# A change to a kernel

A Trainium2 kernel in raw Bass. Each change is traced through the code before it is run; then its result is given, and at the end why.

## The inputs

From the reference program:

~~~python
D_MODEL = 1024
BATCH = 1
SEQ = 512
DEPTH = 1
DEC_BATCH = 8
DEC_SEQ = 1
PAST_LEN = 4096
PAGE_SIZE = 128
HEAD_DIM = 64
ATTN_SCALE = HEAD_DIM ** -0.5
N_HEADS_A = 8
WIDTH_A = N_HEADS_A * HEAD_DIM
SB_BIAS_HI = -5.0
SB_BIAS_LO = -8.0
DILATED_GROUPS = ((128, 1), (512, 4), (2048, 16))
N_GROUPS_B = len(DILATED_GROUPS)
HEADS_PER_GROUP_B = 4
N_HEADS_B = N_GROUPS_B * HEADS_PER_GROUP_B
WIDTH_B = N_HEADS_B * HEAD_DIM
WIDTH_B_OUT = HEADS_PER_GROUP_B * HEAD_DIM
IN_WIDTH = 3 * WIDTH_A + 3 * WIDTH_B + 2 * D_MODEL
Q_BLOCK = 128
N_EXPERT_GROUPS = 4
EXPERTS_PER_GROUP = 8
N_EXPERTS = N_EXPERT_GROUPS * EXPERTS_PER_GROUP
D_EXPERT = 512
TOP_K_INNER = 2
RMS_EPS = 1e-6
kernel_name = "hybrid_stickbreak_dilated_hmoe_step"
~~~

The reference program's inputs, by name, type and shape:

~~~text
x_prompt: float32 [1, 512, 1024]
x_sample: float32 [8, 1, 1024]
cache_k_a: float32 [1, 320, 128, 8, 64]
cache_v_a: float32 [1, 320, 128, 8, 64]
page_table: int32 [8, 32]
cache_kv_b0: float32 [1, 8, 128, 2, 4, 64]
cache_kv_b1: float32 [1, 8, 512, 2, 4, 64]
cache_kv_b2: float32 [1, 8, 2048, 2, 4, 64]
g_attn: float32 [1, 1024]
w_in: float32 [1, 1024, 5888]
b_sb: float32 [1, 8]
w_br_a: float32 [1, 512, 1024]
w_br_b: float32 [1, 256, 1024]
w_o: float32 [1, 1024, 1024]
g_ffn: float32 [1, 1024]
w_group: float32 [1, 1024, 4]
b_group: float32 [1, 4]
w_expert: float32 [1, 1024, 32]
b_expert: float32 [1, 32]
w_gate_e: float32 [1, 32, 1024, 512]
w_up_e: float32 [1, 32, 1024, 512]
w_down_e: float32 [1, 32, 512, 1024]
g_final: float32 [1024]
~~~

## The kernel

This version passes the check below. Parts that the changes do not touch are left out, as marked.

~~~python
from contextlib import ExitStack
import numpy as np
import concourse.bass as bass
from concourse import mybir
F32 = mybir.dt.float32
F32R = mybir.dt.float32r
I32 = mybir.dt.int32
U32 = mybir.dt.uint32
ALU = mybir.AluOpType
ACT = mybir.ActivationFunctionType
AX = mybir.AxisListType.X
P = 128
D = 1024
KC = D // P
SEQ = 512
NB = SEQ // P
DEC = 8
TOK = SEQ + DEC
HD = 64
HA = 8
WA = HA * HD
SLOTS_B = 4
GROUPS = ((128, 1), (512, 4), (2048, 16))
NG = len(GROUPS)
HB = NG * SLOTS_B
WB = HB * HD
WBO = SLOTS_B * HD
# ... lines 28 to 33 left out
TILES = (3 * WA + 3 * WB) // P
GATE_TILES = 2 * D // P
QK_TILES = 2 * (WA + WB) // P
# ... lines 37 to 39 left out
EXPERTS = 32
E_GROUPS = 4
E_PER = EXPERTS // E_GROUPS
FF = 512
FC = FF // P
# ... lines 45 to 51 stand in the diff
OPEN = 1
NBLK = NB + 1
SLOPES = [[2.0 ** (-8.0 * (g * SLOTS_B + s + 1) / HB) for s in range(SLOTS_B)] for g in range(NG)]
def constants():
    p = np.arange(P)[:, None]
# ... lines 57 to 60 left out
    parts = {
        "ident": (p == f),
        "later_eq": (p >= f),
        "before": (p < f),
# ... lines 65 to 68 left out
        "ones": np.ones((P, P)),
        "own_head": (np.arange(WA)[None, :] // HD == p % HA),
        "iota": np.broadcast_to(np.arange(SLOT)[None, :], (P, SLOT)),
        "steps": np.broadcast_to(SLOT * (np.arange(TOK // SLOT)[None, :] + 1), (P, TOK // SLOT)),
        "pair0": (2 * t + 1) * (t < TOK),
        "pair1": (2 * t + 2) * (t < TOK),
        "token": (t + 1) * (t < TOK),
        "real": (t < TOK),
# ... lines 77 to 81 left out
        "row_bias": np.concatenate([-np.array(SLOPES[g])[None, :] * d * (P - p)
                                    for g, (_, d) in enumerate(GROUPS)], axis=1),
        "own_slot": (np.arange(WBO)[None, :] // HD == p % SLOTS_B),
# ... lines 85 to 95 left out
class Chain:
    def __init__(self, eng, sem):
        self.eng, self.sem, self.base, self.k = eng, sem, 0, 0
    def __call__(self, ins):
        self.k += 1
        ins.then_inc(self.sem, 1)
        self.eng.wait_ge(self.sem, self.base + self.k)
    def enter(self, i, per):
        self.before = self.base + self.k
        self.base, self.k = self.before + i * per, 0
    def leave(self, per, trips):
        assert self.k == per, (self.k, per)
        self.base, self.k = self.before + per * trips, 0
class Kernel:
    def __init__(self, nc, ctx, io, at):
        self.nc, self.ctx, self.io, self.at, self.sems = nc, ctx, io, at, []
    def sb(self, name, shape, dt=F32, ctx=None):
        return (ctx or self.ctx).enter_context(self.nc.sbuf_tensor(name, shape, dt))
    def ps(self, name, shape, ctx):
        return ctx.enter_context(self.nc.psum_tensor(name, shape, F32))
    def sem(self, name, ctx):
        sem = ctx.enter_context(self.nc.semaphore(name))
        self.sems.append(sem)
        return sem
    def pool_sem(self, name):
        return self.ctx.enter_context(self.nc.semaphore(name))
# ... lines 122 to 124 left out
    def const(self, name, rows=P):
        a, b = self.at[name]
        first, second = self.at["rel"][0], self.at["row_bias"][0]
        if b <= first:
            return self.consts[0:rows, a:b]
        if b <= second:
            return self.tables_b[0:rows, a - first:b - first]
        return self.tables_d[0:rows, a - second:b - second]
# ... lines 133 to 150 left out
def shift_pieces():
    out = []
    for g, (wlen, _) in enumerate(GROUPS):
# ... lines 154 to 158 left out
def shift(k, eng, pieces):
    for g, at, n in pieces:
        r = SHIFT_RUN if n % SHIFT_RUN == 0 else n
        v = lambda ap: ap.rearrange("b (n r) e -> n b (r e)", r=r)
        eng.dma_start(v(k.io[f"o_kvs{g}"][:, at:at + n, :]),
# ... lines 164 to 171 left out
def wa_of(k):
    return k.qk[:, 0:2 * WA // P, :].rearrange("p c n -> p (c n)")[:, 0:WA // P * D].rearrange("p (c n) -> p c n", n=D)
def wb_of(k):
    return k.scores[:].rearrange("p b h n -> p (b h n)").rearrange("p (c n) -> p c n", n=D)
def gate_of(k, a, b):
    flat = k.ring[:].rearrange("p s n -> p (s n)")
    at = (RING - GATES_FIRST) * ROWS_K * WA if b <= EARLY_TILES else -EARLY_TILES * 2 * TOK
    return flat[:, at + a * 2 * TOK:at + b * 2 * TOK].rearrange("p (c k n) -> p c k n", k=2, n=TOK)
def load_gates(k, sp, part):
    for what in range(2):
        a, b = ((0, EARLY_TILES), (EARLY_TILES, KC))[part]
        sp.dma_start(gate_of(k, a, b)[:, :, what], k.io["gates"].rearrange("p (k c) n -> p k c n", k=2)[:, what, a:b])\
            .then_inc(k.gates_in[part], 16)
def kv_b(k, b, g):
    i = b % (DEC // 2) * NG + g
    return k.qk[:, 2 * WA // P + 2 * (i // 2) + b // (DEC // 2), i % 2 * WBO:(i % 2 + 1) * WBO]
def load_samples_b(k, eng, what, samples, sem):
    for b in samples:
        for g, (_, d) in enumerate(GROUPS):
            eng.dma_start(kv_b(k, b, g), k.io[f"cache_kv_b{g}"][0, b].rearrange(
                "(n d) k h e -> n d k (h e)", d=d)[:, 0, what, :]).then_inc(sem, 16)
def prepare(k):
    nc = k.nc
    with ExitStack() as ctx:
        x = k.v_rows[:].rearrange("p b n -> p (b n)").rearrange("p (b n) -> p b n", n=D)
        junk = k.oT[:].rearrange("p c n -> p (c n)")[:, 0:D]
# ... lines 198 to 213 left out
        with nc.Block() as block:
# ... lines 215 to 242 left out
            def _(dve):
# ... lines 244 to 251 left out
                for b in range(NBLK):
                    r = rows_of(b)
                    dve.wait_ge(turned, b + 1)
                    dve.tensor_tensor(k.hT[:, :, b * P:b * P + r], tr[:, b % 2, :, 0:r],
                                      k.g_attn[:].unsqueeze(2).to_broadcast([P, KC, r]),
# ... lines 257 to 259 left out
                link(dve.tensor_tensor(page_f[:], page_f[:], k.const("page_of").unsqueeze(1).to_broadcast(
# ... lines 261 to 276 left out
def project(k):
    nc = k.nc
    H = TOK // 2
    N = TILES + GATE_TILES
    A = DEC * HA
    HEADS = (("q", 0, 4), ("k", 4, 8), ("v", 8, 12), ("q", 12, 18), ("k", 18, 24), ("v", 24, 30), ("gate", 30, N))
    kind = [what for what, a, b in HEADS for _ in range(a, b)]
    qk_at = {t: n for n, t in enumerate(t for t in range(N) if kind[t] in "qk")}
    with ExitStack() as ctx:
        w, w_in = k.w, k.w_in
        stage = k.sb("stage", [P, 2, TOK], ctx=ctx)
        krows = k.oT[:].rearrange("p c n -> p (c n)")[:, 0:NB * WB].rearrange("p (b n) -> p b n", b=NB)
        qrep = k.sb("q_rep", [P, DEC, WA], ctx=ctx)
# ... lines 290 to 292 left out
        rp = k.ps("rep_ps", [P, 512], ctx)
        flat = qrep[:].rearrange("p b n -> p (b n)")
        wt, run = flat[:, 0:A * PAGES], flat[:, A * PAGES:].rearrange("p (a r) -> p a r", r=ROWS_K)
        flat = k.oT[:].rearrange("p c n -> p (c n)")
# ... lines 297 to 307 left out
        def rows_at(t):
            if kind[t] == "k":
                return krows[:, :, (t - 4 if t < 8 else t - 18) * P:][:, :, 0:P]
            return k.v_rows[:, :, (t - 8 if t < 12 else t - 24 + WA // P) * P:][:, :, 0:P]
        def tile_of(t):
            return k.qk[:, qk_at[t], :] if t in qk_at else stage[:, t % 2, :]
        with nc.Block() as block:
            @block.sync
            def _(sp):
# ... lines 317 to 319 left out
                for m in range(2, N // 2):
# ... lines 321 to 324 left out
                    if m == 6:
                        sp.wait_ge(s["laid"], 8)
                        sp.dma_start(io["o_ka"].rearrange("(b p) n -> p b n", p=P), krows[:, :, 0:WA])\
                            .then_inc(k_out, 16)
                    if m == 8:
                        sp.wait_ge(s["laid"], 12)
                        sp.dma_start(io["o_va"].rearrange("(b p) n -> p b n", p=P), k.v_rows[:, :, 0:WA])\
                            .then_inc(v_out, 16)
                    if m == 14:
                        sp.wait_ge(s["laid"], 24)
                        for g in range(NG):
                            keep = min(GROUPS[g][0], SEQ) // P
                            sp.dma_start(io[f"o_kvp{g}"][:, 0:WBO].rearrange("(b p) n -> p b n", p=P),
                                         krows[:, NB - keep:NB, g * WBO:(g + 1) * WBO]).then_inc(k_out, 16)
                    if m == 17:
                        sp.wait_ge(s["laid"], 30)
                        for g in range(NG):
                            keep = min(GROUPS[g][0], SEQ) // P
                            sp.dma_start(io[f"o_kvp{g}"][:, WBO:2 * WBO].rearrange("(b p) n -> p b n", p=P),
                                         k.v_rows[:, NB - keep:NB, WA + g * WBO:WA + (g + 1) * WBO])\
                                .then_inc(v_out, 16)
                        sp.dma_start(io["o_kas"], k.samp[0:DEC, WA:2 * WA]).then_inc(k_out, 16)
                        sp.dma_start(io["o_vas"], k.samp[0:DEC, 2 * WA:3 * WA]).then_inc(v_out, 16)
                        for g, (wlen, _) in enumerate(GROUPS):
                            for c, sem in ((0, k_out), (1, v_out)):
                                at = 3 * WA + (1 + c) * WB + g * WBO
                                sp.dma_start(io[f"o_kvs{g}"][:, wlen - 1, c * WBO:(c + 1) * WBO],
                                             k.samp[0:DEC, at:at + WBO]).then_inc(sem, 16)
# ... lines 353 to 361 left out
            def _(pe):
                def turn(t):
# ... lines 364 to 370 left out
                    pe.transpose(ts[0:DEC, 0:P], tile_of(t)[:, SEQ:TOK],
                                 k.const("ident")).then_inc(s["turned"], 1)
                def later_keys():
                    pe.wait_ge(s["rep_laid"], DEC)
                    pe.wait_ge(s["totals"], 1)
                    pe.matmul(rp[:], k.const("later"), run[:, :, ROWS_K - 1], start=True, stop=False)
                    pe.matmul(rp[:], k.const("ones"), rest.rearrange("p a g -> p (a g)"), start=False,
                              stop=True).then_inc(s["later"], 1)
                for t in range(N):
# ... lines 380 to 386 left out
                    for half in range(2):
                        for c in range(KC):
                            last = pe.matmul(pp[:, j, half, 0:H], w[:, m % 2, c, j * P:(j + 1) * P],
                                             k.hT[:, c, half * H:(half + 1) * H], start=(c == 0), stop=(c == KC - 1))
# ... lines 391 to 393 left out
                    if 4 <= t < 4 + DEC:
# ... lines 395 to 399 left out
                        pe.matmul(rp[:], k.const("ident", DEC)[:, b:b + 1].to_broadcast([DEC, P]),
                                  k.samp[0:DEC, 0:WA], start=True, stop=True).then_inc(s["rep"], 1)
            @block.scalar
            def _(act):
                def keep(t):
# ... lines 405 to 412 left out
                    if kind[t] == "gate":
                        act.wait_ge(s["kept"], t + 1)
                        act.dma_start(io["gates"][:, t - TILES, :], stage[:, t % 2, :]).then_inc(gate_out[t % 2], 16)
# ... lines 416 to 423 left out
                for t in range(N):
# ... lines 425 to 427 left out
                    if 4 <= t < 4 + DEC:
                        b = t - 4
                        act.wait_ge(s["rep"], b + 1)
                        act.activation(qrep[:, b, :], rp[:], ACT.Copy).then_inc(s["rep_laid"], 1)
                    if t == N - 5:
# ... lines 433 to 435 left out
                        act.activation(wt, wt, ACT.Ln, bias=k.const("ones")[:, 0:1]).then_inc(s["logged"], 1)
# ... lines 437 to 488 left out
def attend(k):
# ... lines 490 to 515 left out
    with ExitStack() as ctx:
# ... lines 517 to 545 left out
        def used_all(eng, b):
            n = N_GROUPS + b * GROUPS_K + GROUPS_K - 1
            eng.wait_ge(k.ring_used[n % RING], n // RING + 1)
        with nc.Block() as block:
# ... lines 550 to 573 left out
            def _(pe):
# ... lines 575 to 623 left out
                def score_b(n, g):
# ... lines 625 to 628 left out
                    for i in range(2):
                        slot = 2 * j + i
# ... lines 631 to 645 left out
                def mix(n, lot):
                    if n < 0 or lot >= len(lots(n)):
                        return
                    j, qb = PAIRS[n]
                    if lot == 0:
                        if n + 2 < HA:
                            pe.wait_ge(s["z_kept"], n + 3)
                        else:
                            pe.wait_ge(s["less"], HA)
                        if n:
                            pe.wait_ge(s["y_kept"], n)
                    pe.wait_ge(s["laid"], lots_before[n] + lot + 1)
                    bl = blocks_of(qb)
                    for c, blk in enumerate(lots(n)[lot]):
                        g, kb = bl[blk]
                        for i in range(2):
                            at = WA + g * WBO + (2 * j + i) * HD
                            last = pe.matmul(mp[i * HD:(i + 1) * HD, :], k.v_rows[:, kb, at:at + HD],
                                             pt[:, (lots_before[n] + lot) % PT, c, i, :], start=(blk == 0),
                                             stop=(blk == len(bl) - 1))
                    last.then_inc(s["mixed"], 1)
# ... lines 667 to 715 left out
            def _(dve):
                def first(h):
# ... lines 718 to 728 left out
                        last = dve.tensor_tensor(soft[:, d], soft[:, d], k.const("before"), ALU.mult)
# ... lines 730 to 795 left out
            def _(act):
# ... lines 797 to 801 left out
                def softplus(h):
# ... lines 803 to 805 left out
                    act.activation(soft[:], soft[:], ACT.Ln, bias=k.const("ones")[:, 0:1]).then_inc(s["logged"], 1)
# ... lines 807 to 809 left out
                def keep_out(i):
                    act.wait_ge(s["o_made"], i + 1)
                    act.activation(k.oT[:, i, 0:SEQ], op[:], ACT.Copy).then_inc(s["o_kept"], 1)
                def keep_columns(b):
                    act.wait_ge(s["col_made"], b + 1)
                    act.activation(k.oT[:, 0:WA // P, SEQ + b], vp[:, 0:WA // P], ACT.Copy).then_inc(s["col_kept"], 1)
# ... lines 816 to 832 left out
                def keep_y(n):
                    j, qb = PAIRS[n]
                    act.wait_ge(s["mixed"], lots_before[n + 1])
                    act.activation(k.oT[:, WA // P + j, qb * P:(qb + 1) * P], mp, ACT.Copy).then_inc(s["y_kept"], 1)
# ... lines 837 to 864 left out
def merge(k):
    nc = k.nc
    BS = DEC * SLOTS_B
# ... lines 868 to 872 left out
    with ExitStack() as ctx:
# ... lines 874 to 900 left out
        ps = k.ps("mg_ps", [P, 8, 512], ctx)
# ... lines 902 to 908 left out
        with nc.Block() as block:
# ... lines 910 to 930 left out
            def _(pe):
                def replicate(b):
                    if b:
                        pe.wait_ge(s["rep_used"], b)
                    for c in range(2):
                        last = pe.matmul(ps[:, 6 + c, 0:HW], k.const("ident", DEC)[:, b:b + 1].to_broadcast([DEC, P]),
                                         k.samp[0:DEC, Q0 + c * HW:Q0 + (c + 1) * HW], start=True, stop=True)
                    last.then_inc(s["rep"], 1)
                def tile(t):
# ... lines 940 to 942 left out
                    for h in range(2):
                        for c in range(CA):
                            last = pe.matmul(ps[:, 2 * (t % 2) + h, 0:H], wa[:, c, n:n + P],
                                             k.oT[:, c, h * H:(h + 1) * H], start=(c == 0), stop=(c == CA - 1))
# ... lines 947 to 951 left out
                    for c in range(CB):
                        last = pe.matmul(ps[:, 4 + t % 2, :], wb[:, c, n:n + P], k.oT[:, CA + c, 0:SEQ],
# ... lines 954 to 983 left out
                def score_rows():
# ... lines 985 to 988 left out
                    for g in range(NG):
                        last = pe.matmul(ps[0:BS, 7, g:g + 1], dn[:, g].rearrange("p b s -> p (b s)"),
                                         k.const("ones", DEC)[:, 0:1], start=True, stop=True)
# ... lines 992 to 1000 left out
                def values():
                    pe.wait_ge(s["laid"], 1)
                    pe.wait_ge(s["values_in"], 16 * DEC * NG)
                    for g in range(NG):
                        pe.matmul(ps[0:BS, 6, 0:WBO], pn[:, g, :], k.samp[0:DEC, V0 + g * WBO:V0 + (g + 1) * WBO],
                                  start=(g == 0), stop=False)
                    for b0 in range(0, DEC, 4):
                        for g in range(NG):
                            for q in range(4):
                                last = pe.matmul(ps[q * BS:(q + 1) * BS, 6, 0:WBO], alone[:, b0 + q, g, :],
# ... lines 1011 to 1019 left out
                def samples_b():
                    pe.wait_ge(s["cols_kept"], 1)
                    for t in range(KC):
                        for c in range(CB):
                            last = pe.matmul(ps[:, 5, t * DEC:(t + 1) * DEC], wb[:, c, t * P:(t + 1) * P],
                                             k.oT[:, CA + c, SEQ:TOK], start=(c == 0), stop=(c == CB - 1))
# ... lines 1026 to 1062 left out
            def _(act):
# ... lines 1064 to 1073 left out
                def place(b):
                    r = rows_of(b)
                    act.wait_ge(s["h_turned"], b + 1)
                    act.activation(hT[:, :, b * P:b * P + r], ps[:, 2:4, :].rearrange("p a (c n) -> p (a c) n", n=P)[
                        :, :, 0:r], ACT.Copy).then_inc(s["placed"], 1)
# ... lines 1079 to 1085 left out
                place(0)
                place(1)
                norm(2)
                act.wait_ge(s["cols"], 1)
                act.activation(k.oT[:, CA:CA + CB, SEQ:TOK], ps[:, 7, 0:CB * DEC].rearrange("p (c b) -> p c b", b=DEC),
                               ACT.Copy).then_inc(s["cols_kept"], 1)
                place(2)
                norm(3)
                norm(4)
                place(3)
                place(4)
            @block.vector
            def _(dve):
                link = Chain(dve, own)
                def mix(t):
                    if t in (0, EARLY_TILES):
                        dve.wait_ge(k.gates_in[t // EARLY_TILES], 32)
                    dve.wait_ge(s["ya"], t + 1)
                    at = 2 * (t % 2)
                    dve.tensor_tensor(mixT[:, t, :].rearrange("p (h n) -> p h n", h=2),
                                      gate(t)[:, 0, :].rearrange("p (h n) -> p h n", h=2), ps[:, at:at + 2, 0:H],
                                      ALU.mult).then_inc(s["part_a"], 1)
                    dve.wait_ge(s["yb"], t + 1)
                    if t:
                        dve.wait_ge(s["mixed"], t)
                    dve.tensor_tensor(part, gate(t)[:, 1, 0:SEQ], ps[:, 4 + t % 2, :], ALU.mult)\
                        .then_inc(s["part_b"], 1)
                    dve.wait_ge(s["part_a"], t + 1)
                    dve.wait_ge(s["part_b"], t + 1)
                    dve.tensor_tensor(mixT[:, t, 0:SEQ], mixT[:, t, 0:SEQ], part, ALU.add).then_inc(s["mixed"], 1)
                def scores(b):
# ... lines 1117 to 1119 left out
                    for g in range(NG):
                        for c in range(2):
                            lo, hi = max(g * WBO, c * HW), min((g + 1) * WBO, (c + 1) * HW)
                            if lo < hi:
                                last = dve.tensor_tensor(prod[:, lo:hi], kv_b(k, b, g)[:, lo - g * WBO:hi - g * WBO],
# ... lines 1125 to 1146 left out
                link(dve.tensor_tensor(prod[0:DEC, :], k.samp[0:DEC, Q0:Q0 + WB], k.samp[0:DEC, K0:K0 + WB], ALU.mult))
                link(dve.tensor_reduce(sn[:].rearrange("p g s -> p (g s)"),
                                       prod[0:DEC, :].rearrange("p (n d) -> p n d", d=HD), axis=AX, op=ALU.add))
                for g in range(NG):
                    link(dve.tensor_tensor(dn[:, g], sn[:, g].unsqueeze(1).to_broadcast([DEC, DEC, SLOTS_B]),
                                           k.const("ident", DEC)[:, 0:DEC].unsqueeze(2).to_broadcast(
                                               [DEC, DEC, SLOTS_B]), ALU.mult))
                for t in range(KC):
                    if t >= 2:
                        scores(t - 2)
                    mix(t)
                for a, e in ((0, EARLY_TILES), (EARLY_TILES, KC)):
                    link(dve.tensor_copy(gate_s[:, a:e], gate_of(k, a, e)[:, :, 1, SEQ:TOK]))
# ... lines 1160 to 1165 left out
                for g in range(NG):
                    last = dve.scalar_tensor_tensor(
                        sc[:, g], sc[:, g], SCALE,
                        k.const("row_bias")[:, g * SLOTS_B:(g + 1) * SLOTS_B].unsqueeze(1).to_broadcast(
# ... lines 1170 to 1176 left out
                link(dve.tensor_scalar(pr[:, :, P:P + 1], ps[0:BS, 7, 0:NG].unsqueeze(2), SCALE, None, ALU.mult))
# ... lines 1178 to 1183 left out
                dve.tensor_tensor(xs[:], pr[:, :, P:P + 1].to_broadcast([BS, NG, DEC]),
                                  k.const("own_sample", BS).unsqueeze(1).to_broadcast([BS, NG, DEC]),
# ... lines 1186 to 1191 left out
                wide = [P, DEC, NG, BS]
                dve.tensor_tensor(alone[:], pt[:].unsqueeze(1).to_broadcast(wide),
                                  k.const("one_sample").rearrange("p (b n) -> p b n", b=DEC).unsqueeze(2)
                                  .to_broadcast(wide), ALU.mult).then_inc(s["laid"], 1)
                add(4)
                dve.wait_ge(s["values"], 1)
                dve.tensor_tensor(om[:], ps[:, 6, 0:WBO], k.const("own_slot"), ALU.mult).then_inc(s["own_kept"], 1)
# ... lines 1199 to 1204 left out
                dve.tensor_tensor(mixT[:, :, SEQ:TOK], mixT[:, :, SEQ:TOK], gate_s[:], ALU.add)\
# ... lines 1206 to 1213 left out
def route(k):
    nc = k.nc
    NR = E_GROUPS + EXPERTS
    MUL = TOK // SLOT
    BIG = 64.0
    done = k.done_semaphores()
    with ExitStack() as ctx:
# ... lines 1221 to 1235 left out
        both = small("both", EXPERTS)
        rank = small("rank", EXPERTS)
        tmp = small("tmp", EXPERTS)
        col = {n: small("col_" + n, 1) for n in ("rank", "full", "pos", "eid", "base", "slot", "some")}
        at_pos = [small(f"at_pos{n}", SLOT) for n in range(2)]
        at_slot = [small(f"at_slot{n}", 2 * ALL_SLOTS) for n in range(2)]
        cmp_ = k.sb("rt_cmp", [P, EXPERTS, MUL], ctx=ctx)
        more = k.sb("rt_more", [P, EXPERTS], ctx=ctx)
        upto = k.sb("rt_upto", [P, EXPERTS], ctx=ctx)
        base = k.sb("rt_base", [P, EXPERTS], ctx=ctx)
        which = k.sb("rt_which", [1, MORE, EXPERTS], ctx=ctx)
# ... lines 1247 to 1253 stand in the diff
            "tables", "slots")}
        own = k.sem("rt_dve", ctx)
# ... lines 1256 to 1265 stand in the diff
                    pool.sem_clear(sem)
            @block.scalar
            def _(act):
                act.wait_ge(s["chosen"], 1)
                act.activation(eg[:], shifted[:], ACT.Exp).then_inc(s["exped"], 1)
                act.wait_ge(s["chosen"], 2)
                act.activation(e2[:], e2[:], ACT.Exp).then_inc(s["exped"], 1)
            @block.tensor
# ... lines 1274 to 1289 stand in the diff
                        n += 1
                last.then_inc(s["tables"], 1)
            @block.vector
            def _(dve):
                link = Chain(dve, own)
                tt = lambda o, a, b, op: link(dve.tensor_tensor(o, a, b, op))
                wide = lambda ap, n: ap.to_broadcast([P, NBLK, n])
                real = k.const("real").unsqueeze(2)
                iota = lambda n: k.const("iota")[:, 0:n].unsqueeze(1).to_broadcast([P, NBLK, n])
                def first_largest(vals, n, most, onehot):
                    link(dve.tensor_reduce(most[:], vals, axis=AX, op=ALU.max))
                    tt(pick[:, :, 0:n], vals, wide(most[:], n), ALU.is_equal)
                    link(dve.scalar_tensor_tensor(pick[:, :, 0:n], pick[:, :, 0:n], -BIG, iota(n), ALU.mult, ALU.add))
                    link(dve.tensor_reduce(low[:], pick[:, :, 0:n], axis=AX, op=ALU.min))
                    tt(onehot[:], pick[:, :, 0:n], wide(low[:], n), ALU.is_equal)
                first_largest(lg[:, :, 0:E_GROUPS], E_GROUPS, mx[0], oh_g)
                dve.tensor_tensor(shifted[:], lg[:, :, 0:E_GROUPS], wide(mx[0][:], E_GROUPS), ALU.subtract)\
                    .then_inc(s["chosen"], 1)
                flat = [P, NBLK, E_GROUPS, E_PER]
                tt(by_g[:], lg[:, :, E_GROUPS:NR].rearrange("p b (g e) -> p b g e", g=E_GROUPS),
                   oh_g[:].unsqueeze(3).to_broadcast(flat), ALU.mult)
# ... lines 1311 to 1315 left out
                for q in range(2):
                    tt(one[q][:], oh_g[:].unsqueeze(3).to_broadcast(flat),
                       oh_k[q][:].unsqueeze(2).to_broadcast(flat), ALU.mult)
                    f = one[q][:].rearrange("p b g e -> p b (g e)")
                    tt(f, f, wide(real, EXPERTS), ALU.mult)
                oh = [o[:].rearrange("p b g e -> p b (g e)") for o in one]
                dve.tensor_tensor(both[:], oh[0], oh[1], ALU.add).then_inc(s["chosen"], 1)
                dve.wait_ge(s["exped"], 2)
                link(dve.tensor_reduce(pg[:], eg[:], axis=AX, op=ALU.add))
                link(dve.reciprocal(pg[:], pg[:]))
                link(dve.tensor_scalar(col["some"][:], e2[:], 1.0, None, ALU.add))
                link(dve.reciprocal(col["some"][:], col["some"][:]))
                tt(k.gate[:, :, 0:1], pg[:], col["some"][:], ALU.mult)
                tt(k.gate[:, :, 1:2], k.gate[:, :, 0:1], e2[:], ALU.mult)
# ... lines 1330 to 1336 stand in the diff
                tt(base[:], upto[:], more[:], ALU.subtract)
                tt(which[:], upto[0:1, :].unsqueeze(1).to_broadcast([1, MORE, EXPERTS]),
                   k.const("iota", 1)[:, 0:MORE].unsqueeze(2).to_broadcast([1, MORE, EXPERTS]), ALU.is_le)
                link(dve.tensor_reduce(eid[:], which[:], axis=AX, op=ALU.add))
                link(dve.tensor_scalar(k.owner[:], eid[:], float(EXPERTS - 1), None, ALU.min))
                link(dve.tensor_copy(k.n_more[:], upto[0:1, EXPERTS - 1:EXPERTS]))
                for q in range(2):
                    def total(out, table):
                        tt(tmp[:], oh[q], table, ALU.mult)
# ... lines 1346 to 1348 left out
                    total(c["eid"], iota(EXPERTS))
                    total(c["base"], base[:].unsqueeze(1).to_broadcast([P, NBLK, EXPERTS]))
                    tt(pick[:], wide(c["rank"][:], MUL), steps.unsqueeze(1).to_broadcast([P, NBLK, MUL]), ALU.is_ge)
# ... lines 1352 to 1355 left out
                    tt(c["slot"][:], c["base"][:], c["full"][:], ALU.add)
                    tt(c["slot"][:], c["slot"][:], c["eid"][:], ALU.subtract)
                    link(dve.tensor_scalar(c["slot"][:], c["slot"][:], float(EXPERTS - 1), None, ALU.add))
                    tt(c["slot"][:], c["slot"][:], c["some"][:], ALU.mult)
                    tt(c["slot"][:], c["slot"][:], c["eid"][:], ALU.add)
                    tt(at_pos[q][:], iota(SLOT), wide(c["pos"][:], SLOT), ALU.is_equal)
                    sl = at_slot[q][:, :, 0:ALL_SLOTS]
# ... lines 1363 to 1370 stand in the diff
                link(dve.tensor_scalar(empty[:], v, 0.0, float(NONE), ALU.is_equal, ALU.mult))
                for n in range(2):
                    part = slice(n * ALL_SLOTS, (n + 1) * ALL_SLOTS)
                    link(dve.scalar_tensor_tensor(k.index[:, n, 0:ALL_SLOTS], v[:, part], -1.0, empty[:, part],
                                                  ALU.add, ALU.add))
def load_half(k, sp, slot, q, e):
    name, c = (("w_gate_e", KC), ("w_up_e", KC), ("w_down_e", FC))[q // 2]
# ... lines 1378 to 1384 stand in the diff
        raw, raw_in = k.raw, k.raw_in
        xg = k.sb("ex_xg", [SLOT, 2, D], ctx=ctx)
        xT = k.sb("ex_xT", [P, KC, SLOT], ctx=ctx)
        sg = k.sb("ex_sg", [SLOT, FF], ctx=ctx)
        hm = k.sb("ex_hm", [SLOT, FF], ctx=ctx)
# ... lines 1390 to 1398 left out
        x_in = [k.pool_sem(f"ex_x_in{j}") for j in range(2)]
        y_out = [k.pool_sem(f"ex_y_out{j}") for j in range(2)]
        from_laid = [k.sem(f"ex_from_laid{j}", ctx) for j in range(2)]
        used = [k.sem(f"ex_used{n}", ctx) for n in range(RING_W)]
        s = {n: k.sem("ex_" + n, ctx) for n in (
# ... lines 1404 to 1430 stand in the diff
                    for j in range(2):
# ... lines 1432 to 1465 stand in the diff
                    pool.dma_start(opened[:, j:j + 1], k.io["g_final"].unsqueeze(0)[:, 0:1]).then_inc(y_out[j], 16)
                def gather(j):
                    pool.indirect_dma_start(xg[:, j, :], None, k.io["h2"], bass.IndirectOffsetOnAxis(
                        ap=from_row[:, j, :], axis=0), bounds_check=TOK - 1, oob_is_err=False).then_inc(x_in[j], 16)
                def x_next(i, j):
                    pool.wait_ge(from_laid[j], i + 2)
# ... lines 1472 to 1478 stand in the diff
                    pool.sem_inc(go_pool, 1)
                    pool.indirect_dma_start(k.io["pairs"], bass.IndirectOffsetOnAxis(ap=to_row[:, j, :], axis=0),
                                            yg[:, j, :], None, bounds_check=2 * TOK - 1,
                                            oob_is_err=False).then_inc(y_out[j], 16)
# ... lines 1483 to 1486 left out
                passes(pool, none, down, x_next, none)
                for j in range(2):
                    pool.wait_ge(y_out[j], 16 * TRIPS + 16)
                    pool.wait_ge(x_in[j], 16 * (TRIPS + 1))
# ... lines 1491 to 1494 left out
                        pool.wait_ge(x_in[j], 16 * (ALL + 1))
            @block.scalar
            def _(act):
                def lay_x(e):
# ... lines 1499 to 1509 stand in the diff
                passes(act, gate_up, down, lambda i, j: lay_x(i * 2 + (j + 1)), none)
            @block.vector
            def _(dve):
                dve.sem_inc(s["h_made"], OPEN)
                def lay(dst, n, slot, j, sem):
                    dve.tensor_copy(dst[:, j, :], k.index[:, n, bass.ds(slot, 1)]).then_inc(sem, 1)
                def gate_up(i, j):
# ... lines 1517 to 1526 stand in the diff
                    lay(from_row, 1, i * 2 + (j + 2), j, from_laid[j])
                def mix(i, j):
                    dve.wait_ge(s["h_turned"], i * 2 + (j + 1) + OPEN)
                    dve.tensor_copy(hmT[:], hp[:, :, 0:SLOT]).then_inc(s["h_laid"], 1)
# ... lines 1531 to 1533 left out
                passes(dve, gate_up, down, x_next, mix)
            @block.tensor
            def _(pe):
                for sem in used:
                    pe.sem_inc(sem, OPEN)
                pe.sem_inc(s["h_turned"], OPEN)
                def turn(i, j):
                    pe.wait_ge(x_in[j], i * 16 + 16)
                    pe.sem_inc(go_pe, 1)
                    v = xg[:, j, :].rearrange("t (p c) -> t c p", c=KC)
                    for c in range(KC):
                        last = pe.transpose(xp[:, c, :], v[:, c, :], k.const("ident", SLOT)[:, 0:SLOT])
# ... lines 1546 to 1554 stand in the diff
                                at = SLOT * (1 - n)
                                last = pe.matmul(gp[at:at + SLOT, j], xT[:, c, :],
                                                 raw[:, slot, c1 * FF:(c1 + 1) * FF],
# ... lines 1558 to 1567 stand in the diff
                                o = c1 * D + h * 512
                                last = pe.matmul(yp[h * SLOT:(h + 1) * SLOT, j], hmT[:, c, :],
                                                 raw[:, slot, o:o + 512], start=(c == 0), stop=(c == FC - 1))
                        last.then_inc(used[slot], 1)
                def x_next(i, j):
                    turn(i + j, 1 - j)
                def mix(i, j):
                    pe.wait_ge(s["h_made"], i * 2 + (j + 1) + OPEN)
                    pe.sem_inc(go_pe, 1)
                    v = hm.rearrange("t (p c) -> t c p", c=FC)
                    for c in range(FC):
                        last = pe.transpose(hp[:, c, 0:SLOT], v[:, c, :], k.const("ident", SLOT)[:, 0:SLOT])
                    last.then_inc(s["h_turned"], 1)
                turn(0, 0)
                passes(pe, gate_up, down, x_next, mix)
def finish(k):
    nc = k.nc
    with ExitStack() as ctx:
# ... lines 1586 to 1648 left out
def outputs():
    out = [("o_y", (SEQ, D)), ("o_ys", (DEC, D)), ("o_ka", (SEQ, WA)), ("o_va", (SEQ, WA)),
           ("o_kas", (DEC, WA)), ("o_vas", (DEC, WA))]
    out += [(f"o_kvp{g}", (min(w, SEQ), 2 * WBO)) for g, (w, _) in enumerate(GROUPS)]
    out += [(f"o_kvs{g}", (DEC, w, 2 * WBO)) for g, (w, _) in enumerate(GROUPS)]
    return out
def build(nc, io, at, stop=99):
    with ExitStack() as ctx:
        k = Kernel(nc, ctx, io, at)
        k.consts = k.sb("consts_sb", [P, at["rel"][0]])
        k.g_attn = k.sb("g_attn_sb", [P, KC])
# ... lines 1660 to 1668 stand in the diff
        k.lg = k.sb("lg", [P, NBLK, E_GROUPS + EXPERTS])
        k.gate = k.sb("gate", [P, NBLK, 2])
        k.index = k.sb("index", [SLOT, 2, ALL_SLOTS + 2], U32)
# ... lines 1672 to 1677 stand in the diff
            k.ring_in = [k.sem(f"ring_in{n}", inner) for n in range(RING)]
            k.ring_used = [k.sem(f"ring_used{n}", inner) for n in range(RING)]
            k.keys_in = [k.sem(f"keys_in{n}", inner) for n in range(2)]
            k.gates_in = [k.sem(f"gates_in{n}", inner) for n in range(2)]
            k.wa_in, k.wb_in = k.sem("wa_in", inner), k.sem("wb_in", inner)
            with ExitStack() as projecting:
                k.hT = k.sb("hT", [P, KC, TOK], ctx=projecting)
                k.w = k.sb("w_slots", [P, 2, KC, 2 * P], ctx=projecting)
                k.w_in = [k.sem(f"w_in{j}", projecting) for j in range(2)]
                for f in steps[:2]:
                    f(k)
            with ExitStack() as attending:
                k.tables_b = k.sb("tables_b", [P, at["row_bias"][0] - at["rel"][0]], ctx=attending)
                for f in steps[2:3]:
# ... lines 1692 to 1702 stand in the diff
                @block.sync
                def _(sp):
                    sp.wait_ge(k.shifted, 16 * len(shift_pieces()))
def kernel(**inputs):
    import concourse.bacc as bacc
# ... lines 1708 to 1718 left out
    io["h2"] = nc.dram_tensor("h2_rows", (TOK, D), F32).ap()
    io["gates"] = nc.dram_tensor("gate_rows", (P, GATE_TILES, TOK), F32).ap()
    io["pairs"] = nc.dram_tensor("pair_rows", (2 * TOK, D), F32).ap()
# ... lines 1722 to 1725 left out
    return (g[0].reshape(1, SEQ, D), g[1].reshape(DEC, 1, D),
            g[2].reshape(1, 1, SEQ, HA, HD), g[3].reshape(1, 1, SEQ, HA, HD),
            g[4].reshape(1, DEC, 1, HA, HD), g[5].reshape(1, DEC, 1, HA, HD),
            *(g[6 + n].reshape(1, 1, min(w, SEQ), *kv) for n, (w, _) in enumerate(GROUPS)),
            *(g[9 + n].reshape(1, DEC, w, *kv) for n, (w, _) in enumerate(GROUPS)))
~~~

## The check

Each version is built for the chip and then run in the instruction-level simulator with its race detector on. The run must end, and the outputs must be finite and agree with the reference within bounds. A version can fail by a data race, a semaphore race, a deadlock, NaN or inf, wrong values, a read of memory that it has not written, or a refusal by the build. The simulator fills memory that was never written with NaN and refuses most reads of bytes that still belong to an earlier tile.

## Change 1, to the kernel above

~~~diff
--- before.py
+++ after.py
@@ -45,7 +45,8 @@
 SLOT = 64
 MORE = 16
 ALL_SLOTS = EXPERTS + MORE
-RING_W = 12
+SETS = 3
+RING_W = 6 * SETS
 HALF = KC // 2 * FF
 NONE = 1 << 20
 FAR = 1e30
@@ -1247,7 +1248,6 @@
         eid = k.sb("rt_eid", [1, MORE], ctx=ctx)
         empty = k.sb("rt_empty", [SLOT, 2 * ALL_SLOTS], ctx=ctx)
         rp = k.ps("rt_rp", [P, 512], ctx)
-        cp = k.ps("rt_cp", [P, 512], ctx)
         tp = k.ps("rt_tp", [P, 512], ctx)
         s = {n: k.sem("rt_" + n, ctx) for n in (
             "chosen", "exped", "ranks",
@@ -1256,10 +1256,8 @@
         with nc.Block() as block:
             @block.sync
             def _(sp):
-                for n, slot in enumerate((0, 1, 2, 3, 6, 7, 8, 9)):
-                    load_half(k, sp, slot, (0, 2, 1, 3)[n % 4], n // 4)
-                for n in range(2):
-                    load_half(k, sp, 10 + n, 4 + n, 0)
+                for e in range(SETS):
+                    load_expert(k, sp, e, e)
             @block.gpsimd
             def _(pool):
                 for sem in done:
@@ -1274,16 +1272,18 @@
             def _(pe):
                 pe.wait_ge(s["chosen"], 3)
                 for b in range(NBLK):
-                    for b2 in range(b + 1):
-                        pe.matmul(rp[:, b * EXPERTS:(b + 1) * EXPERTS], k.const("before" if b2 == b else "ones"),
-                                  both[:, b2, :], start=(b2 == 0), stop=(b2 == b))
-                for b in range(NBLK):
-                    last = pe.matmul(cp[:, 0:EXPERTS], k.const("ones"), both[:, b, :], start=(b == 0),
-                                     stop=(b == NBLK - 1))
+                    pe.matmul(rp[:, (b + 1) * EXPERTS:(NBLK + 1) * EXPERTS].rearrange("p (b e) -> p b e", e=EXPERTS),
+                              k.const("ones"), both[:, b:b + 1, :].to_broadcast([P, NBLK - b, EXPERTS]),
+                              start=(b == 0), stop=(b == NBLK - 1), skip_group_check=True)
+                pe.matmul(rp[:, 0:EXPERTS], k.const("before"), both[:, 0, :], start=True, stop=True,
+                          skip_group_check=True)
+                last = pe.matmul(rp[:, EXPERTS:NBLK * EXPERTS], k.const("before"),
+                                 both[:, 1:NBLK, :].rearrange("p b e -> p (b e)"), start=False, stop=True,
+                                 skip_group_check=True)
                 last.then_inc(s["ranks"], 1)
-                pe.wait_ge(s["slots"], 1)
                 n = 0
                 for q in range(2):
+                    pe.wait_ge(s["slots"], q + 1)
                     for b in range(NBLK):
                         last = pe.matmul(tp[0:SLOT, 0:2 * ALL_SLOTS], at_pos[q][:, b, :], at_slot[q][:, b, :],
                                          start=(n == 0), stop=(n == 2 * NBLK - 1))
@@ -1330,7 +1330,7 @@
                 dve.wait_ge(s["ranks"], 1)
                 steps = k.const("steps")
                 link(dve.tensor_copy(rank[:].rearrange("p b e -> p (b e)"), rp[:, 0:NBLK * EXPERTS]))
-                tt(cmp_[:], cp[:, 0:EXPERTS].unsqueeze(2).to_broadcast([P, EXPERTS, MUL]),
+                tt(cmp_[:], rp[:, NBLK * EXPERTS:(NBLK + 1) * EXPERTS].unsqueeze(2).to_broadcast([P, EXPERTS, MUL]),
                    steps.unsqueeze(1).to_broadcast([P, EXPERTS, MUL]), ALU.is_gt)
                 link(dve.tensor_reduce(more[:], cmp_[:], axis=AX, op=ALU.add))
                 link(dve.tensor_tensor_scan(upto[:], k.const("ones")[:, 0:EXPERTS], more[:], 0.0, ALU.mult, ALU.add))
@@ -1363,8 +1363,8 @@
                     sl2 = at_slot[q][:, :, ALL_SLOTS:2 * ALL_SLOTS]
                     tt(sl, iota(ALL_SLOTS), wide(c["slot"][:], ALL_SLOTS), ALU.is_equal)
                     tt(sl2, sl, wide(k.const("token").unsqueeze(2), ALL_SLOTS), ALU.mult)
-                    tt(sl, sl, wide(k.const(f"pair{q}").unsqueeze(2), ALL_SLOTS), ALU.mult)
-                dve.sem_inc(s["slots"], 1)
+                    dve.tensor_tensor(sl, sl, wide(k.const(f"pair{q}").unsqueeze(2), ALL_SLOTS), ALU.mult)\
+                        .then_inc(s["slots"], 1)
                 dve.wait_ge(s["tables"], 1)
                 v = tp[0:SLOT, 0:2 * ALL_SLOTS]
                 link(dve.memset(k.index[:], NONE))
@@ -1378,7 +1378,12 @@
     rows = slice(q % 2 * c // 2, (q % 2 + 1) * c // 2)
     sp.dma_start(k.raw[:, slot].rearrange("p (c n) -> p c n", c=c // 2),
                  k.io[name][0, bass.ds(e, 1)].rearrange("a (p c) n -> p (a c) n", c=c)[:, rows])\
-        .then_inc(k.raw_in[slot // 2], 16)
+        .then_inc(k.raw_in[slot], 16)
+def load_expert(k, sp, which, e, free=None):
+    for n, q in enumerate((0, 2, 1, 3, 4, 5)):
+        if free is not None:
+            free(6 * which + n)
+        load_half(k, sp, 6 * which + n, q, e)
 def experts(k):
     nc = k.nc
     with ExitStack() as ctx:
@@ -1404,27 +1409,25 @@
             "cleared", "turned", "x_laid", "silu", "h_made", "h_turned", "h_laid", "y_high", "y_kept", "to_laid")}
         go_pe, go_pool = k.sem("ex_go_pe", ctx), k.sem("ex_go_pool", ctx)
         TRIPS, ALL = EXPERTS // 2, ALL_SLOTS // 2
-        def gu_slots(j):
-            return [6 * j + n for n in range(4)]
-        def down_slots(j):
-            return (10, 11) if j == 0 else (4, 5)
-        def fills(i, j, what):
-            return i + (0 if what == "down" and j == 1 else 1)
+        FILLS = [len(range(n, EXPERTS, SETS)) for n in range(2)]
+        assert FILLS[0] == FILLS[1]
+        def place(i, j):
+            if isinstance(i, int):
+                return (i * 2 + j) % SETS, (i * 2 + j) // SETS + 1
+            return j, i + (FILLS[0] - TRIPS + 1)
+        def gu_slots(which):
+            return [6 * which + n for n in range(4)]
+        def down_slots(which):
+            return [6 * which + n for n in (4, 5)]
         def passes(eng, gate_up, down, x_next, mix):
-            def pair(i, first):
-                gate_up(i, 0)
-                if not first:
-                    down(i - 1, 1, i)
-                x_next(i, 0)
-                mix(i, 0)
-                gate_up(i, 1)
-                down(i, 0, i + 1)
-                x_next(i, 1)
-                mix(i, 1)
-            pair(0, True)
-            with eng.Fori(1, TRIPS) as i:
-                pair(i, False)
-            down(TRIPS - 1, 1, TRIPS)
+            for i in range(TRIPS):
+                for j in range(2):
+                    gate_up(i, j)
+                    if i or j:
+                        down(i - (1 - j), 1 - j)
+                    x_next(i, j)
+                    mix(i, j)
+            down(TRIPS - 1, 1)
             n = eng.value_load(k.n_more[0:1, 0:1], min_val=0, max_val=MORE)
             with eng.If(n > 0):
                 with eng.Fori(TRIPS, ALL) as i:
@@ -1432,34 +1435,20 @@
                         gate_up(i, j)
                         x_next(i, j)
                         mix(i, j)
-                        down(i, j, i + 1)
+                        down(i, j)
         none = lambda *_: None
         with nc.Block() as block:
             @block.sync
             def _(sp):
-                def load_gu(i, j):
-                    for n, slot in enumerate(gu_slots(j)):
-                        sp.wait_ge(used[slot], i + OPEN)
-                        load_half(k, sp, slot, (0, 2, 1, 3)[n], i * 2 + j)
-                def load_down(i, j, before):
-                    for n, slot in enumerate(down_slots(j)):
-                        sp.wait_ge(used[slot], before + OPEN)
-                        load_half(k, sp, slot, 4 + n, i * 2 + j)
-                with sp.Fori(1, TRIPS) as i:
-                    load_gu(i, 0)
-                    load_down(i - 1, 1, i - 1)
-                    load_gu(i, 1)
-                    load_down(i, 0, i)
-                load_down(TRIPS - 1, 1, TRIPS - 1)
+                for e in range(SETS, EXPERTS):
+                    load_expert(k, sp, e % SETS, e, lambda slot: sp.wait_ge(used[slot], e // SETS + OPEN))
                 n = sp.value_load(k.n_more[0:1, 0:1], min_val=0, max_val=MORE)
                 with sp.If(n > 0):
                     with sp.Fori(TRIPS, ALL) as i:
                         for j in range(2):
                             e = sp.value_load(k.owner[0:1, bass.ds(i * 2 + (j - EXPERTS), 1)], min_val=0,
                                               max_val=EXPERTS - 1)
-                            for n, slot in enumerate((*gu_slots(j), *down_slots(j))):
-                                sp.wait_ge(used[slot], i + OPEN)
-                                load_half(k, sp, slot, (0, 2, 1, 3, 4, 5)[n], e)
+                            load_expert(k, sp, j, e, lambda slot: sp.wait_ge(used[slot], place(i, j)[1] - 1 + OPEN))
             @block.gpsimd
             def _(pool):
                 for j in range(2):
@@ -1472,7 +1461,7 @@
                     pool.wait_ge(s["turned"], i * 2 + (j + 1))
                     pool.sem_inc(go_pool, 1)
                     gather(j)
-                def down(i, j, fill):
+                def down(i, j):
                     pool.wait_ge(s["y_kept"], i * 2 + (j + 1))
                     pool.wait_ge(s["y_high"], i * 2 + (j + 1))
                     pool.wait_ge(s["to_laid"], i * 2 + (j + 1))
@@ -1499,11 +1488,13 @@
                     act.wait_ge(s["turned"], e + 1)
                     act.activation(xT[:], xp[:], ACT.Copy).then_inc(s["x_laid"], 1)
                 def gate_up(i, j):
-                    act.wait_ge(used[gu_slots(j)[3]], fills(i, j, "gu") + OPEN)
+                    which, fill = place(i, j)
+                    act.wait_ge(used[gu_slots(which)[3]], fill + OPEN)
                     act.wait_ge(s["h_made"], i * 2 + j + OPEN)
                     act.activation(sg[:], gp[SLOT:2 * SLOT, j], ACT.Silu).then_inc(s["silu"], 1)
-                def down(i, j, fill):
-                    act.wait_ge(used[down_slots(j)[1]], fill + OPEN)
+                def down(i, j):
+                    which, fill = place(i, j)
+                    act.wait_ge(used[down_slots(which)[1]], fill + OPEN)
                     act.wait_ge(y_out[j], i * 16 + 16)
                     act.activation(yg[:, j, 512:D], yp[SLOT:2 * SLOT, j], ACT.Copy).then_inc(s["y_high"], 1)
                 lay_x(0)
@@ -1517,10 +1508,11 @@
                     dve.wait_ge(s["silu"], i * 2 + (j + 1))
                     dve.wait_ge(s["h_turned"], i * 2 + j + OPEN)
                     dve.tensor_tensor(hm[:], sg[:], gp[0:SLOT, j], ALU.mult).then_inc(s["h_made"], 1)
-                def down(i, j, fill):
+                def down(i, j):
                     dve.wait_ge(y_out[j], i * 16 + 16)
                     lay(to_row, 0, i * 2 + j, j, s["to_laid"])
-                    dve.wait_ge(used[down_slots(j)[1]], fill + OPEN)
+                    which, fill = place(i, j)
+                    dve.wait_ge(used[down_slots(which)[1]], fill + OPEN)
                     dve.tensor_copy(yg[:, j, 0:512], yp[0:SLOT, j]).then_inc(s["y_kept"], 1)
                 def x_next(i, j):
                     dve.wait_ge(x_in[j], i * 16 + 16)
@@ -1546,9 +1538,11 @@
                     last.then_inc(s["turned"], 1)
                 def gate_up(i, j):
                     pe.wait_ge(s["x_laid"], i * 2 + (j + 1))
+                    which, fill = place(i, j)
                     for half in range(2):
-                        slots = gu_slots(j)[2 * half:2 * half + 2]
-                        pe.wait_ge(raw_in[slots[0] // 2], fills(i, j, "gu") * 32)
+                        slots = gu_slots(which)[2 * half:2 * half + 2]
+                        for slot in slots:
+                            pe.wait_ge(raw_in[slot], fill * 16)
                         for c1 in range(KC // 2):
                             c = half * (KC // 2) + c1
                             for n, slot in enumerate(slots):
@@ -1558,10 +1552,11 @@
                                                  start=(c == 0), stop=(c == KC - 1))
                                 if c1 == KC // 2 - 1:
                                     last.then_inc(used[slot], 1)
-                def down(i, j, fill):
+                def down(i, j):
                     pe.wait_ge(s["h_laid"], i * 2 + (j + 1))
-                    pe.wait_ge(raw_in[down_slots(j)[0] // 2], fill * 32)
-                    for half, slot in enumerate(down_slots(j)):
+                    which, fill = place(i, j)
+                    for half, slot in enumerate(down_slots(which)):
+                        pe.wait_ge(raw_in[slot], fill * 16)
                         for c1 in range(FC // 2):
                             c = half * (FC // 2) + c1
                             for h in range(2):
@@ -1660,9 +1655,8 @@
         k.b_sb = k.sb("b_sb_sb", [P, HA])
         k.run = k.sb("run_sb", [P, N_GROUPS], U32)
         k.shifted = ctx.enter_context(nc.semaphore("shifted"))
+        k.raw_in = [ctx.enter_context(nc.semaphore(f"raw_in{q}")) for q in range(RING_W)]
         steps = STEPS[:stop]
-        k.oT = k.sb("oT", [P, (WA + WBO) // P, TOK])
-        k.samp = k.sb("samp", [P, TILES * P])
         k.h2_out = ctx.enter_context(nc.semaphore("h2_out"))
         k.v_rows = k.sb("v_rows", [P, NB, WA + WB])
         k.x1 = k.v_rows[:].rearrange("p b n -> p (b n)").rearrange("p (b n) -> p b n", n=D)
@@ -1672,6 +1666,8 @@
         k.owner = k.sb("owner", [1, MORE], I32)
         k.n_more = k.sb("n_more", [1, 1], I32)
         with ExitStack() as inner:
+            k.oT = k.sb("oT", [P, (WA + WBO) // P, TOK], ctx=inner)
+            k.samp = k.sb("samp", [P, TILES * P], ctx=inner)
             k.qk = k.sb("qk", [P, QK_TILES, TOK], ctx=inner)
             k.scores = k.sb("scores", [P, DEC, HA, PAGES], ctx=inner)
             k.ring = k.sb("ring", [P, RING, ROWS_K * WA], ctx=inner)
@@ -1692,11 +1688,11 @@
                     f(k)
             for f in steps[3:4]:
                 f(k)
-        k.raw = k.sb("raw", [P, RING_W, HALF])
-        k.raw_in = [ctx.enter_context(nc.semaphore(f"raw_in{q}")) for q in range(RING_W // 2)]
-        for f in steps[4:5]:
-            f(k)
-        for f in steps[5:]:
+        with ExitStack() as channel:
+            k.raw = k.sb("raw", [P, RING_W, HALF], ctx=channel)
+            for f in steps[4:6]:
+                f(k)
+        for f in steps[6:]:
             f(k)
         if stop > 3:
             with nc.Block() as block:
~~~

### Trace

**Step 1. The hunks.**
- Constants: `SETS = 3`, `RING_W = 6 * SETS` = 18 slots (was 12). One slot is HALF = 4·512 = 2048 floats = 8 KiB per partition.
- Route PSUM: `cp` goes, and `rp` now also carries columns 160..191.
- Route sync: six loads for each of experts 0, 1, 2 through `load_expert`.
- Route PE: new rank matmuls in `rp`, and `slots` is waited for per q.
- Route DVE: the totals are read from `rp[:, 160:192]`, and `slots` is incremented by the last product of each q.
- `load_half` increments `raw_in[slot]` by 16.
- Experts: `place`, `gu_slots`, `down_slots`, unrolled `passes`, sync loads, and waits on `used` and `raw_in`.
- Build: `raw_in` moves earlier, `oT` and `samp` move into `inner`, and `raw` goes into `channel` around steps 4 and 5.

**Step 2. Space.** `raw` grows by 6·8192 = 49152 B to 147456 B. `oT` is 6·520·4 = 12480 B and `samp` 3840·4 = 15360 B, and both are gone by then. `v_rows` is 20480 B. Several tables are left out, so the total cannot be formed. The printed parts (144 KiB, 20 KiB, xg 8 KiB, xT, sg and hm 2 KiB each) show no overflow. The semaphores grow by 18, against the 256 on the core, of which some are reserved; their full number is not printed.

**Step 3. Early loads over the old tenants.** Could route's loads into `raw` overwrite `oT` or `samp` while they are still read? The printed readers are in project and merge, each inside its own `nc.Block()` before route. Route, experts and `finish` show no printed use of them, though `finish` is left out. No fault is visible here.

**Step 4. Ring arithmetic.** Do fills and waits agree? `place(0,0)` = (0,1), `place(0,1)` = (1,1), `place(1,0)` = (2,1), `place(1,1)` = (0,2). In the middle, `place(8,0)` is e = 16, giving (1,6). The last, `place(15,1)`, is e = 31, giving (1,11). PE waits for `raw_in[slot] >= fill*16`. Sync loads e = 3 after `used[slot] >= 1 + OPEN` = 2, which is PE's opening increment plus one use. For e = 31 it waits for 10+1 = 11, which is ten uses. Each agrees.

`FILLS` is [11, 11], so the dynamic branch at i = 16 gives 16 + (11−16+1) = fill 12. Sync there waits for used >= 12, which is eleven uses plus OPEN. The lambdas capture `e`, `i` and `j`, but are called at once inside the same trip. This closes.

**Step 5. Unrolled `passes`.** For i = 0 the order is gate_up(0,0), x_next, mix, gate_up(0,1), down(0,0), x_next, mix. For i = 1 it starts gate_up(1,0), down(0,1). The end is down(15,1). This is the old order, so the PSUM hand-overs through `h_made`, `h_laid` and `y_kept` keep their counts. Load order is 0, 2, 1, 3, 4, 5 into slots 6w..6w+5, and `gu_slots` and `down_slots` match it. In `down`, PE waits for each half separately before reading it. No deadlock appears: sync for e = 3 needs only expert 0's uses.

**Step 6. `slots`.** The last product of each q increments the semaphore without `link`. What runs next on DVE? For q = 0 it is q = 1's `total`, which reads `oh`, writes `tmp`, and does not read `at_slot[0]`. PE waits for `q + 1`, so it reads `at_slot[0]` after 1 and `at_slot[1]` after 2. The increment rides on the producing instruction. Sound.

**Step 7. The rank matmuls.** NBLK = 5 and EXPERTS = 32. The first loop, on one 2 KiB bank:
- b = 0: `start=True`, columns 32..191, five copies of ones·both[0]; the bits of 32..191 are set.
- b = 1: columns 64..191 accumulate. b = 4: columns 160..191 accumulate.

After the loop, block m's columns hold the sum over the blocks before m, and 160..191 hold the totals. Shapes are legal: at most 160 columns, a repeated moving operand, contiguous output.

Then comes `pe.matmul(rp[:, 0:EXPERTS], k.const("before"), both[:, 0, :], start=True, stop=True,`. Does this `start` touch columns beyond 0..31? The Trainium skill's PSUM page states that a first-flag matmul clears the written-bits of the whole 2 KiB bank over the quadrants it writes, leaving the data. All 128 partitions are written, so all four quadrants are cleared. The bits of columns 32..191 become clear.

Next is `pe.matmul(rp[:, EXPERTS:NBLK * EXPERTS], ... start=False`. By the same page a matmul without the flag overwrites where the bit is clear. Columns 32..159 therefore become before·both[b] alone, and the sums of earlier blocks are lost. `skip_group_check=True` waives the group check and does not restore bits. PE order is fixed, so this happens on every schedule. Columns 160..191 are not written again and keep correct totals.

**Step 8. Consequence.** `rank` is copied from `rp[:, 0:160]`. For each of blocks 1..4 the ranks of an expert restart at 0. There are 2·520 = 1040 assignments over 32 experts, so an expert inevitably has tokens in several blocks, and these get the same `pos` and `slot`. The table matmul over `at_pos` and `at_slot` then adds their `pair` numbers: tokens 10, 140 and 270 with q = 0 give 21+281+541 = 843, so row 842 instead of rows 20, 280 and 540. Larger sums exceed 2·TOK−1 = 1039 and are skipped (`oob_is_err=False`). Gather indices are sums too, and sums above TOK−1 are skipped.

**Step 9. What shows first.** `pairs` has 1040 rows, and without collisions each row gets one index. With collisions fewer than 1040 distinct indices exist, so some rows cannot be written. The only printed writer of `pairs` is the scatter in pool's `down`. `finish` is left out, but it is the natural reader of those rows, and never-written memory holds NaN. If an unseen line clears `pairs`, the result would instead be finite and wrong.

**Step 10. Weighing.** Ring, loop order, slot semaphores and moved buffers trace cleanly. The certain fault is the second `start=True` in `rp`, which wipes the written-bits of the running sums. It ends neither in a hang nor in a race, but in token tables with collided entries. Unwritten `pairs` rows should bring NaN into the outputs; wrong finite values are the next likeliest sign.

Verdict before the run: it produces NaN or inf (chance of passing: 10 in 100).

### Result

The version produced NaN or inf.

~~~text
NonfiniteError: pair_rows has 245760 nan elements, 93.75%
~~~

## Trying a fix

Step 7 found this fault. The message's 245760 elements of `pair_rows` are 240 rows of D = 1024, and 93.75% makes the tested part 256 rows, likely one block's pairs: Step 9's unwritten rows. The repair opens the bank once only, at `b == 0`.

~~~diff
--- before.py
+++ after.py
@@ -1276,5 +1276,5 @@
                               k.const("ones"), both[:, b:b + 1, :].to_broadcast([P, NBLK - b, EXPERTS]),
                               start=(b == 0), stop=(b == NBLK - 1), skip_group_check=True)
-                pe.matmul(rp[:, 0:EXPERTS], k.const("before"), both[:, 0, :], start=True, stop=True,
+                pe.matmul(rp[:, 0:EXPERTS], k.const("before"), both[:, 0, :], start=False, stop=True,
                           skip_group_check=True)
                 last = pe.matmul(rp[:, EXPERTS:NBLK * EXPERTS], k.const("before"),
~~~

The flag at `b == 0` clears the written-bits of the whole bank and sets those of columns 32..191. Columns 0..31 stay clear, so the patched matmul overwrites there, and the last one adds to the kept sums of columns 32..159. Every rank is then distinct within its expert. No space or count changes. The remaining risk is a second fault in the left-out `finish` or in the end of the run, which the NaN may have hidden. Chance of passing: 88 in 100.

The patched version passed the check.

The run confirms the cause and that nothing hidden behind the NaN fails the check; the patched version was not run on a chip. The patch cures the fault, keeps every hunk of the change and adds no wait. The block reading of the 256 rows rests on left-out lines and was marked likely. Placing the columns 0..31 matmul first with the only `start=True` would also mend it.

## Why change 1 failed

The deciding rule is the Trainium skill's PSUM page: a first-flag matmul clears the written-bits of its whole 2 KiB bank over the quadrants it writes, and a later matmul without the flag overwrites where a bit is clear. The earlier kernel also started five times in this bank, but each group finished before the next started, so no unfinished sum was lost.

A chip would be harmed: the page measured this clearing on trn2, without any error raised. Chip not run.

The trace in hindsight. The forecast was right. Step 7 decided it, by asking whether the `start` on columns 0..31 reaches columns beyond them; its columns, copies and totals recount correctly.

Step 8 overstates with "an expert inevitably has tokens in several blocks": 1040 assignments over 32 experts do not force that, since blocks could use separate experts. The inputs made the collisions, and the result shows them. Its "these get the same `pos` and `slot`" is also too wide: only assignments with equal rank within their blocks do. Its example holds for such tokens.

Step 9 rested on left-out lines, guessing that `finish` reads `pairs` and that nothing clears it; the NaN shows that the buffer is read and that those rows were not cleared, though the message does not name the reader. Steps 2 and 3 left the space total and `finish` open; the patched version passes with those hunks unchanged, so neither stops the check.

To carry over. When matmuls sharing one PSUM bank are regrouped or reordered, check that no `start=True` falls between the first and last matmul of any other accumulation on the same bank and quadrants, even at disjoint columns.
